# A change to a kernel

A Trainium2 kernel in raw Bass. Each change is traced through the code before it is run; then its result is given, and at the end why.

## The inputs

From the reference program:

~~~python
D_MODEL = 1024
BATCH = 1
SEQ = 1024
DEPTH = 1
DEC_BATCH = 8
DEC_SEQ = 1
PAST_LEN = 8192
PAGE_SIZE = 128
F32 = jnp.float32
EPS = 1e-6
CHUNK = 64
H_GLA = 6
DK_GLA = 32
DV_GLA = 64
GLA_RANK = 16
GLA_TAU = 16.0
H_DN = 6
DK_DN = 64
DV_DN = 64
CONV_W = 4
CONV_DIM = H_DN * (2 * DK_DN + DV_DN)
H_HG = 4
DK_HG = 64
DV_HG = 64
MIX = H_GLA * DV_GLA + H_DN * DV_DN + H_HG * DV_HG
IN_SIZES = (H_GLA * DK_GLA, H_GLA * DK_GLA, H_GLA * DV_GLA, GLA_RANK, H_GLA * DV_GLA,
            CONV_DIM, H_DN, H_DN, H_DN * DV_DN,
            H_HG * DK_HG, H_HG * DK_HG, H_HG * DV_HG, H_HG * DV_HG)
IN_COLS = 2 * H_GLA * DK_GLA + 2 * H_GLA * DV_GLA + GLA_RANK + CONV_DIM + 2 * H_DN + H_DN * DV_DN + 2 * H_HG * DK_HG + 2 * H_HG * DV_HG
N_GROUPS = 4
EXP_PER_GROUP = 8
N_EXPERTS = N_GROUPS * EXP_PER_GROUP
TOP_K = 2
D_FF_EXPERT = 256
kernel_name = 'hybrid_gla_gdn_hgrn2_hmoe_step'
~~~

The reference program's inputs, by name, type and shape:

~~~text
x_prompt: float32 [1, 1024, 1024]
x_sample: float32 [8, 1, 1024]
state_gla: float32 [1, 8, 6, 32, 64]
state_dn: float32 [1, 8, 6, 64, 64]
state_conv: float32 [1, 8, 3, 1152]
state_hgrn: float32 [1, 8, 4, 64, 64]
norm1_g: float32 [1, 1024]
w_in: float32 [1, 1024, 3740]
gla_wa2: float32 [1, 16, 192]
gla_ba: float32 [1, 192]
gla_norm_g: float32 [1, 64]
dn_conv_w: float32 [1, 4, 1152]
dn_a_log: float32 [1, 6]
dn_dt_bias: float32 [1, 6]
dn_norm_g: float32 [1, 64]
hg_lb_logits: float32 [1, 256]
hg_norm_g: float32 [1, 64]
w_out: float32 [1, 1024, 1024]
norm2_g: float32 [1, 1024]
router_g_w: float32 [1, 1024, 4]
router_g_b: float32 [1, 4]
router_e_w: float32 [1, 1024, 32]
router_e_b: float32 [1, 32]
exp_w1: float32 [1, 32, 1024, 256]
exp_w3: float32 [1, 32, 1024, 256]
exp_w2: float32 [1, 32, 256, 1024]
final_norm_g: float32 [1024]
~~~

## The kernel

This version passes the check below. Parts that the changes do not touch are left out, as marked.

~~~python
from contextlib import ExitStack
import math
import concourse.bass as bass
from concourse import mybir
ALU = mybir.AluOpType
ACT = mybir.ActivationFunctionType
AX = mybir.AxisListType.X
F32 = mybir.dt.float32
I32 = mybir.dt.int32
P = 128
D = 1024
KC = D // P
# ... lines 13 to 15 left out
NTT = NT + 1
# ... lines 17 to 28 left out
def place_experts():
    quads, first, second, rank_of = [], {}, {}, []
    ranks = {"H": 0, "M": N4, "L": N4 + N3}
    def rows(*parts):
        q, at = len(quads), 0
        quads.append([])
        for n, width in parts:
            quads[q].append((at, width, n))
            (first if width == 64 and n not in first else second)[n] = q * 128 + at
# ... lines 38 to 50 left out
    return quads, first, second, rank_of
# ... lines 52 to 55 left out
EARLY = NTT - 1
# ... lines 57 to 61 left out
KEPT = (32, NTT, NTT, 4 * NTT, 4 * N_EXP)
# ... lines 63 to 72 left out
NU = len(CHUNKS)
# ... lines 74 to 89 left out
def shape_constants():
# ... lines 91 to 95 left out
    for n in range(LEVELS):
        s = 1 << n
        second = (t // s) % 2 == 1
        same = (j // (2 * s)) == (i // (2 * s))
        mid = (t // (2 * s)) * 2 * s + s - 1
        q_part = second[None, :] & (j > mid[None, :]) & (j <= i)
        k_part = ~second[None, :] & (j > i) & (j <= mid[None, :])
        f.append((q_part | k_part).astype(float))
        if n < LEVELS - 1:
            upper = same & second[None, :] & ~second[:, None]
            upper_block.append(np.tile(upper[0:64, 0:64], (2, 1)))
            lower_block.append(np.tile(upper.T[0:64, 0:64], (2, 1)))
    f += [j <= i, j > i, np.ones((P, P)), -(i > j).astype(float)]
    f.append(np.broadcast_to(np.arange(P)[None, :], (P, P)))
    f.append(np.arange(P)[:, None] // 32 == np.arange(4 * 64)[None, :] // 64)
    f.append(np.arange(P)[:, None] // 64 == np.arange(2 * 64)[None, :] // 64)
# ... lines 112 to 117 left out
    f.append((j % 64) == np.arange(64)[None, :])
    row = np.repeat(2 * (t[:, None] + P * np.array(SLOT_TILE)[None, :]), 2, 1) + np.arange(2 * NTT)[None, :] % 2 - NONE
    row[NS:, 2 * EARLY - 2:2 * EARLY] = 0
    f.append(row)
# ... lines 122 to 126 left out
C_ONES, C_NST, C_IOTA = C_SUF + P, C_SUF + 2 * P, C_SUF + 3 * P
C_M32, C_M64 = C_IOTA + P, C_IOTA + 3 * P
C_RANK = C_M64 + P
C_LEAD = C_RANK + 2 * P
C_ROW = C_LEAD + N_EXP
C_FOLD = C_ROW + 10
C_DST = C_FOLD + 64
NCONST = C_DST + 2 * NTT
NMASK = (2 * (LEVELS - 1) + 1) * 64
def one_table(nc):
    nc.scalar.preload_act_table_set("natural_log_exp_and_others")
def wait_earlier(eng, sem, tile, back, per=1, n=None):
    n = per if n is None else n
    if isinstance(tile, int):
        if tile >= back:
            eng.wait_ge(sem, (tile - back) * per + n)
    else:
        eng.wait_ge(sem, tile * per + (n - back * per))
def slot_of(t):
    return SLOT_TILE.index(t)
def pieces(ap, *sizes):
    ends = running(sizes)
    return [ap[:, e - n:e] for e, n in zip(ends, sizes)]
def running(sizes):
    return [sum(sizes[:n + 1]) for n in range(len(sizes))]
def spread(ap, n, dim=2):
    return ap.unsqueeze(dim).to_broadcast([P] + list(ap.shape[1:dim]) + [n] + list(ap.shape[dim:]))
# ... lines 154 to 176 stand in the diff
                 spread(t3(ohg, 4), 8, 3), ALU.mult)
    then(ins)
    return lambda d4: tt(t3(d4, 4), lg[:, :, 0:4], spread(mx, 4), ALU.subtract)
def look_up(v, then, n, words, oh, tabs, tmp, uw, uw_i, parts_i, parts):
    w = n * words
    for j in range(words):
        ins = v.tensor_tensor(t3(tmp[:, 32 * n * j:32 * n * j + 32 * n], 32), t3(oh, 32), spread(tabs[:, 32 * j:32 * j + 32], n, 1), ALU.mult)
    then(ins)
    then(v.tensor_reduce(uw, t3(tmp[:, 0:32 * w], 32), AX, ALU.add))
    then(v.tensor_copy(uw_i, uw))
    v.tensor_scalar(parts_i[:, 0:w], uw_i, PACK - 1, None, ALU.bitwise_and)
    then(v.tensor_scalar(parts_i[:, w:2 * w], uw_i, PACK.bit_length() - 1, None, ALU.logical_shift_right))
    then(v.tensor_copy(parts, parts_i))
COLUMNS = 8
def addresses(v, then, n, pos, parts, columns, addr_i, place_i, place, late=None):
    tt, ts, stt = v.tensor_tensor, v.tensor_scalar, v.scalar_tensor_tensor
    far, over, addr, step_up, past, idx, more, shift = pieces(columns, *[n] * COLUMNS)
    if late is None:
        first, second, cap32, ovb = pieces(parts, *[n] * 4)
    else:
        first, second, behind, cap32, ovb, n_early = pieces(parts, *[n] * 6)
    ts(far, pos, float(2 * TS), None, ALU.is_gt)
    tt(step_up, second, first, ALU.subtract)
    stt(over, cap32, float(TS), pos, ALU.mult, ALU.is_lt)
    tt(addr, first, pos, ALU.add)
    then(stt(idx, cap32, -float(TS), pos, ALU.mult, ALU.add))
    if late is not None:
# ... lines 204 to 206 left out
    if late is not None:
        stt(shift, behind, -1.0, more, ALU.add, ALU.mult)
    then(tt(addr, addr, step_up, ALU.add))
    if late is not None:
        v.tensor_reduce(late, more, AX, ALU.add)
# ... lines 212 to 219 left out
class stage_semaphores:
# ... lines 221 to 224 left out
    def semaphore(self, name):
        self.made.append(self.nc.alloc_semaphore(name=name))
        return self.made[-1]
    def __exit__(self, kind, value, trace):
        if kind is None:
# ... lines 230 to 232 left out
def build(nc, A, O):
    with ExitStack() as ctx:
        arena = ctx.enter_context(nc.sbuf_tensor("arena", [P, 53200], F32))
# ... lines 236 to 248 left out
        lg = take(NTT * 36)
# ... lines 250 to 252 left out
        with stage_semaphores(nc) as stage:
            trunk(nc, stage, A, O, lambda a, b: arena[:, a:b], take, psum, bank, const, masks, x2_d, h2_d, lg, rows_d, so_d)
        kept = arena[:, used[0] - sum(KEPT):used[0]]
        limit = used[0] - sum(KEPT)
        used[0] = mark
        with stage_semaphores(nc) as stage:
            experts(nc, stage, A, O, arena, take, bank, const, masks_f, x2_d, h2_d, lg, y2_d, kept)
        assert used[0] <= limit, (used[0], limit)
def trunk(nc, ctx, A, O, arena_cols, take, psum, bank, const, masks, x2_d, h2_d, lg, rows_d, so_d):
# ... lines 262 to 332 left out
    by_rank, best, second, d4, tabs = pieces(s_spare[:, 544 - sum(KEPT):544], *KEPT)
    by_rank = by_rank.bitcast(I32)
    iota = const[:, C_IOTA:C_IOTA + P]
    first_b, second_b = const[:, C_RANK:C_RANK + P], const[:, C_RANK + P:C_RANK + 2 * P]
    key_lead, lead_col, prow = const[:, C_LEAD:C_LEAD + N_EXP], const[:, C_ROW:C_ROW + 1], const[:, C_ROW + 1:C_ROW + 2]
    multiples, dst_f = const[:, C_ROW + 2:C_ROW + 10], const[:, C_DST:C_DST + 2 * NTT]
    lg3 = lg.rearrange("p (t n) -> p t n", n=36)
    e_oh, e_tmp = xc_flat[0][:, 0:512], xc_flat[0][:, 512:1024]
    e_S, e_scratch, e_total = pieces(val[0], 256, 352, 32)
    E2 = 2 * EARLY
    key_row, above, of_rank, ahead, ovT, ovT_b, ovT_p, ovm, e_cols = pieces(cv, 32, 32, 32, 32, P, P, P, 8, 6)
    e_pos, e_uw, e_uw_i, e_parts_i, e_parts, e_columns, e_addr_i, e_place_i, e_place = pieces(
# ... lines 345 to 374 left out
    oc_s, x2_s, h2_s, h2T_s, lg_s = x[R8, :], hT_flat[R8, :], x[R8, :], ng_s, lg[R8, 36 * slot_of(NT):36 * slot_of(NT) + 36]
    hT_s = gate_s
    ONCE = {"once_pe": ["xT_s_mm", "cw_mm", "s_oT_mm", "s_h2T_mm", "s_rt", "e_count_mm", "e_rank_mm", "e_tabs_mm"],
            "once_dve": ["hT_s", "cw", "s_conv", "s_cs", "s_ss", "s_gq", "s_rows", "s_state", "s_use", "s_pre", "s_out",
                         "s_oT", "s_strip", "s_strip", "s_x2", "s_h2", "s_h2T", "s_lg",
# ... lines 380 to 389 left out
    def done(eng, name, t, n=1, per=1):
        eng.wait_ge(step(name), (once[name][1] if name in once else t * per) + n)
# ... lines 392 to 395 left out
    def spot(t, k):
        return LAST_SPOT.get(k) if t == NT - 1 else k
    def have(eng, t, k):
        eng.wait_ge(step("unit_out"), unit_at(t, k) + 1)
    x_flat = A["x_prompt"].rearrange("b s d -> (b s) d")
    xs_flat = A["x_sample"].rearrange("b s d -> (b s) d")
    win_v = A["w_in"].rearrange("l (p c) n -> p (l c) n", c=KC)
    wout_v = A["w_out"].rearrange("l (p c) n -> p (l c) n", c=KC)
    stream = [("in", 0, k) for k in range(NU)]
    for t in range(NT):
        stream += [("in", t + 1, k) for k in range(5)] if t < NT - 1 else []
        stream += [("out", t - 1, m) for m in range(4)] if t else []
        stream += [("in", t + 1, k) for k in (range(5, NU) if t < NT - 2 else LAST_ORDER[5:])] if t < NT - 1 else []
    stream += [("out", NT - 1, m) for m in range(4)]
    def chunk(eng, kind, t, k):
        n = stream.index((kind, t, k))
        eng.wait_ge(step(f"w_in{n % RING}"), 16 * (n // RING + 1))
        return ring[n % RING]
    LIN_STEPS = [(dt, pair, half) for dt in range(4) for pair in range(len(DT_HEADS[dt]) // 2) for half in range(2)]
    LIN = len(LIN_STEPS)
    fill = [(1, 1)] * 3 + [(1, 0)] * 4
    order = []
    n = 0
    for level, (a, b) in enumerate(fill):
        order.append(("P", level))
        for _ in range(a):
            order.append(("lin", n))
            n += 1
# ... lines 424 to 429 stand in the diff
        if 0 < level < 6:
            order.append(("unit", level))
    assert n == LIN
    LOOP_UNIT = NU - 3
    def pair_of(n):
        return psum[:, 512 * n:512 * n + 1024].rearrange("p (b c) -> p b c", b=2)
    def halves(ap):
        return ap.rearrange("p (b c) -> p b c", b=2)
    def slot(h):
        return 3 * (h % 2) + h // 2
    def q_of(dt, rows=slice(0, P)):
        return qk2[rows, dt, :]
    def k_of(dt, rows=slice(0, P)):
        return qk2[rows, 4 + dt, :]
    C_BANKS = (7, 0, 1)
    def conv_rows(k):
        w, n = CHUNKS[k]
        return (raw_s[:, w - QKV0:w - QKV0 + n] if k < 5 else tok_s[:, w:w + n] if w < QKV0
                else tok_s[:, w - CONV:w - CONV + n])
    N_CONST, N_PARAM = 2, 21
    OUT_1, OUT_2, BACK = 5, 2, 16
    with nc.Block() as block:
        @block.sync
        def _(sp):
            pb = lambda ap, n=P: ap.partition_broadcast(n)
            def load_chunk(n):
                kind, t, k = stream[n]
                if n >= RING:
# ... lines 458 to 460 left out
                    elif wt == 0:
# ... lines 462 to 573 left out
        def _(pool):
# ... lines 575 to 580 left out
            def convolve(t):
# ... lines 582 to 590 left out
                part = conv_part if t else dqT
# ... lines 592 to 594 left out
                for i in range(1, 4):
                    done(pool, "tap", t, 2 * i - 1, 6)
                    g.tensor_tensor(part, *tap(i), ALU.mult).then_inc(step("tap"), 1)
                    done(pool, "tap", t, 2 * i, 6)
                    g.tensor_tensor(cv3, cv3, part, ALU.add).then_inc(step("tap" if i < 3 else "conv"), 1)
# ... lines 600 to 678 left out
        def _(act):
# ... lines 680 to 688 left out
            def evict(t, k):
# ... lines 690 to 698 left out
                elif k == 5:
# ... lines 700 to 704 left out
                elif k in (13, 14):
                    at = 0 if k == 13 else 384
                    ins = a(val[t % 2][:, at:at + n], src[:, 0:n], ACT.Copy)
                else:
                    if t:
                        if k in (6, 7, 11, 12):
                            done(act, "gc", t)
                        elif k in (8, 9):
                            done(act, "z", t)
                        elif k == 10:
# ... lines 715 to 721 left out
            def evict_at(t, k):
                if spot(t, k) is not None:
                    evict(t, spot(t, k))
# ... lines 725 to 780 left out
            def body(t):
# ... lines 782 to 867 left out
                for what, m in order:
                    if what == "P" and m:
# ... lines 870 to 872 left out
                    elif what == "lin":
# ... lines 874 to 877 left out
                    elif what == "unit":
                        if m % 2:
                            evict_at(n, LOOP_UNIT + m // 2)
                        elif m == 2 and last:
                            store_s()
                        elif m == 4:
# ... lines 884 to 930 left out
            def norm2(t):
                done(act, "x2", t)
                freed(act, "h2", t)
                freed(act, "lg", t)
# ... lines 935 to 1028 left out
        def _(dve):
# ... lines 1030 to 1032 left out
            v.memset(lg[:, 36 * slot_of(NT):36 * slot_of(NT) + 36], 0.0)
# ... lines 1034 to 1078 left out
                done(dve, "hk_exp", n)
                tt(hk[R, :], hk[R, :], oml[R, :], ALU.mult).then_inc(step("hk"), 1)
                if n:
                    done(dve, "conv", t)
                    ts(cv, cv, CLAMP, None, ALU.max).then_inc(step("cv"), 1)
                done(dve, "ge", n, 3, 3)
                tt(gc[R, 1024:1280], gc[R, 1024:1280], ge[R, 1024:1280], ALU.mult).then_inc(step("hqs"), 1)
            def body(t):
                n, late, last = t + 1, t > 0, t == NT - 1
                prep(n, slice(0, P), columns, bank[1][:, 0:192])
                if last:
                    have(dve, t, 7)
                    ts(gc[:, 0:384], columns(GG, 384), CLAMP, None, ALU.max).then_inc(step("gc_late"), 1)
                    put_oT_s()
                if not t:
                    decay_s()
                done(dve, "ce", t, 3, 3)
                freed(dve, "ks_mm", t)
                tt(dqT_flat, cv, ce, ALU.mult).then_inc(step("cs"), 1)
                if late:
                    residual(t - 1, 0)
                if last:
                    strips_out(0)
                done(dve, "linT_mm", t)
                cp(k_of(0), bank[2][:, 0:P])
                cp(k_of(1, slice(0, 64)), bank[2][0:64, P:2 * P])
# ... lines 1105 to 1110 stand in the diff
                    correct_s()
# ... lines 1112 to 1119 stand in the diff
                done(dve, "gam_exp", t)
                done(dve, "bk", t)
                by_slot = bk.rearrange("p (c b) -> p b c", b=2)
                for b in range(2):
                    ins = tt(h3(gt[:, 384 * b:384 * b + 384], P), h3(gt[:, 384 * b:384 * b + 384], P), bl(by_slot[:, b, :], P), ALU.mult)
                ins.then_inc(step("gtb"), 1)
                freed(dve, "kd", t)
                tt(exk, ex[:, LG_D:LG_B], bk, ALU.mult).then_inc(step("exk"), 1)
                if late:
                    residual(t - 1, 1)
                if last:
                    strips_out(1)
                if late:
                    norm2(t - 1)
                if not t:
                    update_s()
                done(dve, "a_mm", t)
                done(dve, "gtm", t)
                tt(halves(nm), pair_of(2)[:, :, 0:384], halves(gtm), ALU.mult).then_inc(step("nm"), 1)
                done(dve, "att_mm", t)
                done(dve, "gti", t)
                tt(halves(atd), pair_of(6)[:, :, 0:384], halves(gti), ALU.mult).then_inc(step("atd"), 1)
                if late:
                    put_h2T(t - 1)
                if last:
                    norm2_s()
                def scaled(dt):
                    R = slice(0, DT_ROWS[dt])
                    done(dve, "e_exp", t, dt + 1, 4)
                    done(dve, "q2", t)
                    e, q = E[dt % 2][R, :], q_of(dt, R)
                    freed(dve, "olin_mm", t)
                    tt(qs[R, dt * P:dt * P + P], e[:, 896:1024], q, ALU.mult)
                    ins = cp(el[R, dt:dt + 1], e[:, 1023:1024])
                    if dt == 0:
                        tt(near_z(zq[0][R, :]), near(e), near_qk(q), ALU.mult)
                        ins = tt(zq[0][R, 768:832], e[:, 448:512], q[:, 64:128], ALU.mult)
                    ins.then_inc(step("zs"), 1)
                if not t:
                    read_s()
                scaled(0)
                if not t:
                    scale_s()
                if late:
                    logits(t - 1)
                if last:
# ... lines 1166 to 1173 stand in the diff
                        if last and m == 7:
                            early_ranks()
                        if last and m == 9:
                            early_tables()
                        dt, pair, half = LIN_STEPS[m]
                        done(dve, "lin_mm", t, m + 1, LIN)
                        if m == 0:
                            dve.wait_ge(step("pool_const"), 2)
                        h = DT_HEADS[dt][2 * pair]
                        for j in range(4):
                            if j:
                                done(dve, "lin_put", t, 4 * m + j, 4 * LIN)
                            new = pair_of(6)[:, :, 64 * j:64 * j + 64]
                            if 4 * half + j == 6:
                                ins = cp(h3(att, P)[HALF[0], h:h + 2, 64:128], new[HALF[0], :, :])
                            else:
                                ins = v.copy_predicated(h3(att_b)[:, h:h + 2, :], b3(q_mask[4 * half + j], 2, 64), new)
                            ins.then_inc(step("lin_put"), 1)
                    elif what == "TU":
                        if m == 0:
                            done(dve, "p_mm", t, 1, 7)
                            done(dve, "tu_init", t)
                            done(dve, "nm", t)
                            freed(dve, "vn_mm", t)
                        elif m < 6:
                            done(dve, "tT_mm", t, m, 5)
                        elif t + 2 < NT:
# ... lines 1201 to 1239 left out
                v.tensor_reduce(sso, h3(sq2[:, 0:D]), AX, ALU.add).then_inc(step("sso0"), 1)
# ... lines 1241 to 1277 left out
            def logits(t):
                done(dve, "rt_mm", t)
                v.scalar_tensor_tensor(lg[:, 36 * slot_of(t):36 * slot_of(t) + 36],bank[7][:, 0:36], st2[:, 2:3], rb, ALU.mult, ALU.add).then_inc(step("lg"), 1)
            n_chain = [0]
            def then(ins):
                ins.then_inc(step("s_chain"), 1)
                n_chain[0] += 1
                dve.wait_ge(step("s_chain"), n_chain[0])
# ... lines 1286 to 1292 left out
                dve.wait_ge(step("s_states_in"), 48)
                then(cp(s_dec[R_DN, :], s_decay.to_broadcast([48, 64])))
                then(tt(s3, s3, over_v(s_dec), ALU.mult))
            def halve(R, out):
                n = 32
                while n > 1:
                    then(tt(tmp3[R, 0:n], tmp3[R, 0:n], tmp3[R, n:2 * n], ALU.add))
                    n //= 2
                return tt(out, tmp3[R, 0], tmp3[R, 1], ALU.add)
            def read_keys_s():
                then(tt(tmp3[R_DN], s3[R_DN], over_v(s_k[R_DN, :]), ALU.mult))
            def correct_s():
                then(halve(R_DN, ks_s))
                then(tt(s_val[R_DN, :], s_val[R_DN, :], ks_s, ALU.subtract))
                then(ts(s_val[R_DN, :], s_val[R_DN, :], s_beta, None, ALU.mult))
            def update_s():
                then(tt(tmp3, over_v(s_k), over_k(s_val), ALU.mult))
                tt(s3, s3, tmp3, ALU.add).then_inc(step("s_state"), 1)
                done(dve, "s_state", 0)
                then(tt(tmp3, s3, over_v(s_q), ALU.mult))
            def read_s():
                halve(slice(0, P), so).then_inc(step("s_use"), 1)
                done(dve, "s_use", 0)
                tt(so[R_HG, :], so[R_HG, :], gate_s[R_HG, :], ALU.mult).then_inc(step("s_pre"), 1)
            def scale_s():
                done(dve, "s_rso", 0, 3)
# ... lines 1319 to 1328 stand in the diff
                tt(t3(e_S[:, 32 * a:32 * b], 32), oh4[:, :, 0, :], oh4[:, :, 1, :], ALU.add)
                then(gap(d4[:, 4 * a:4 * b]))
            def early_total():
                v.tensor_reduce(e_total, e_S.rearrange("p (t e) -> p e t", e=32), AX, ALU.add).then_inc(step("e_total"), 1)
            F = slice(0, N_EXP)
            key_col, rank, cap, n_ov, ex_col, n_ex = (e_cols[F, n:n + 1] for n in range(6))
            def early_keys():
                done(dve, "e_count_mm", 0)
                v.scalar_tensor_tensor(key_row[F, :], bank[4][F, 32:64], 32.0, key_lead[F, :], ALU.mult, ALU.add)
                then(cp(n_ex, bank[4][F, 0:1]))
                then(v.scalar_tensor_tensor(key_col, n_ex, 32.0, lead_col[F, :], ALU.mult, ALU.add))
                ts(above[F, :], key_row[F, :], key_col, None, ALU.is_lt).then_inc(step("e_above"), 1)
                then(ts(ahead[F, :], key_row[F, :], key_col, None, ALU.is_gt))
                then(v.tensor_reduce(rank, ahead[F, :], AX, ALU.add))
                ts(cap, rank, float(N4), None, ALU.is_lt)
                then(ts(n_ov, rank, float(N4 + N3), None, ALU.is_lt))
                then(tt(cap, cap, n_ov, ALU.add))
                then(ts(cap, cap, float(TS), float(2 * TS), ALU.mult, ALU.add))
                then(tt(cap, n_ex, cap, ALU.subtract))
                then(ts(ovm[F, :], multiples[F, :], cap, None, ALU.is_lt))
                then(v.tensor_reduce(n_ov, ovm[F, :], AX, ALU.add))
                ts(ovT[F, :], ones[F, :], n_ov, None, ALU.mult)
                ts(ovT_b[F, :], ones[F, :], n_ov, -float(PACK), ALU.mult, ALU.mult)
                then(ts(ovT_p[F, :], ones[F, :], n_ov, float(PACK), ALU.mult, ALU.mult))
            def early_ranks():
                done(dve, "e_rank_mm", 0)
                then(ts(of_rank[F, :], bank[4][F, 64:96], prow[F, :], None, ALU.is_equal))
                then(tt(ahead[F, :], of_rank[F, :], iota[F, 0:32], ALU.mult))
                v.tensor_reduce(ex_col, ahead[F, :], AX, ALU.add).then_inc(step("e_rank"), 1)
# ... lines 1358 to 1362 left out
            def early_positions():
                half = EARLY // 2
                oh4 = e_oh.rearrange("p (t k e) -> p t k e", k=2, e=32)
                tmp4 = e_tmp.rearrange("p (t k e) -> p t k e", k=2, e=32)
                for b in range(2):
                    T4 = slice(half * b, half * b + half)
                    for k in range(2):
                        ins = tt(tmp4[:, T4, k, :], oh4[:, T4, k, :], t3(bank[4 + b][:, 384:512], 32), ALU.mult)
                then(ins)
                then(v.tensor_reduce(e_pos, t3(e_tmp, 32), AX, ALU.add))
                dve.sem_inc(step("e_pos"), 1)
            def early_hot():
                tile3, slot3 = t3(e_tile_hot, TAB), t3(e_slot_hot, P)
                then(tt(tile3, spread(iota[:, 0:TAB], E2, 1), spread(e_place[:, 0:E2], TAB), ALU.is_equal))
                tt(tile3, tile3, spread(dst_f[:, 0:E2], TAB), ALU.mult)
                for half in range(2):
                    N = slice(EARLY * half, EARLY * half + EARLY)
                    tt(slot3[:, N, :], spread(iota, EARLY, 1), spread(e_place[:, E2 + N.start:E2 + N.stop], P), ALU.is_equal
# ... lines 1381 to 1397 left out
            def tail_s():
# ... lines 1399 to 1402 left out
                v.scalar_tensor_tensor(lg_s, bank[4][R8, 300:336], st_s[R8, 2:3], rb[R8, :], ALU.mult, ALU.add).then_inc(step("s_lg"), 1)
# ... lines 1404 to 1445 left out
            v.tensor_reduce(ssd[R8, :], h3(ce[R8, 0:768]), AX, ALU.add).then_inc(step("s_ss"), 1)
# ... lines 1447 to 1466 left out
            done(dve, "lg", NT - 1)
        @block.tensor
        def _(pe):
# ... lines 1470 to 1481 left out
            def own_block(ap):
                return lambda h, b: ap[HALF[b], 64 * h:64 * h + 64]
            def diag_block(ap):
                return lambda h, b: ap[HALF[b], P * h + 64 * b:P * h + 64 * b + 64]
            def update_both(new_T, new_U):
                for n in range(H_DN):
                    for out, rows, swap in ((new_T, 1, 0), (new_U, 0, 1), (new_U, 1, 1), (new_T, 0, 0)):
                        h = slot(n ^ rows)
                        C = slice(64 * h, 64 * h + 64)
                        left, right = (pm, U_b) if swap else (U_b, pm)
                        ins = mm(out[HALF[rows if swap else 1 - rows], C], left[HALF[rows], C], right[HALF[rows], C],
                                 start=True, stop=True)
                        if n == H_DN - 1 and (out, rows) == (new_U, 1):
                            ins.then_inc(step("tU_mm"), 1)
                ins.then_inc(step("tT_mm"), 1)
            def blk(ap, h):
                return ap[:, slot(h) * P:slot(h) * P + P]
            def dn(ap, h):
                return ap[64 * (h % 2):64 * (h % 2) + 64, h // 2, :]
            def two_rows(out, left, right):
                for h in range(H_DN):
                    c = h // 2
                    ins = mm(out[h % 2][:, c * P:(c + 1) * P], dn(left, h), dn(right, h), start=True, stop=True)
                return ins
            def unit(t, k, part=None):
                if t >= NT or k is None:
# ... lines 1508 to 1514 stand in the diff
                        if t >= 2:
                            done(pe, "r0", t - 2)
                            done(pe, "oc_dn", t - 2)
                    if g >= 2:
                        pe.wait_ge(step("unit_out"), g - 1)
                if k < 5:
                    for j in range(n // P):
                        for c in range(KC):
# ... lines 1523 to 1531 stand in the diff
                if not k:
                    done(pe, "hT_s", 0)
                if k >= 3:
                    pe.wait_ge(step("s_fill"), k - 2)
                for c in range(KC):
                    for j in range(4):
                        ins = mm(bank[k % 3][32 * j:32 * j + NS, 0:n], hT_s[:, NS * c:NS * c + NS],
                                 w[:, c, n * j:n * j + n], start=(c == 0), stop=(c == KC - 1))
                ins.then_inc(step("s_unit"), 1)
            def turn_x(t):
                done(pe, "xn", t)
                if t:
                    pe.wait_ge(step("unit_out"), t * NU if t == 1 else t * NU)
                xv = x.rearrange("p (t c) -> p c t", c=KC)
                for c in range(KC):
                    ins = tr(bank[(4 if t else 6) + c // 4][:, (c % 4) * P:(c % 4 + 1) * P], xv[:, c, :], ident)
                ins.then_inc(step("xnT_mm"), 1)
            def low_rank_a(t):
                have(pe, t, 5)
                freed(pe, "oc_gla", t)
                if not t:
                    pe.wait_ge(step("s_fill"), NU)
                tr(bank[0][0:16, 0:P], columns(GA, 16), ident).then_inc(step("alT_mm"), 1)
            def low_rank_b(t):
                freed(pe, "s_dn0", t)
                done(pe, "alT", t + 1)
                mm(bank[1][:, 0:192], alT[0:16, :], wa2[0:16, :], start=True, stop=True).then_inc(step("z_mm"), 1)
            def body(t):
                n, late, last = t + 1, t > 0, t == NT - 1
                low_rank_a(t)
                if last:
                    unit(t, LATE[0])
                unit(n, spot(n, 0))
                low_rank_b(t)
                if last:
                    for k in LATE[1:]:
                        unit(t, k)
                unit(n, spot(n, 1))
                unit(n, spot(n, 2))
# ... lines 1571 to 1575 left out
                unit(n, spot(n, 3))
# ... lines 1577 to 1580 left out
                unit(n, spot(n, 4))
# ... lines 1582 to 1602 left out
                unit(n, spot(n, 5))
                unit(n, spot(n, 6))
                unit(n, spot(n, 7))
# ... lines 1606 to 1609 left out
                unit(n, spot(n, 8))
                unit(n, spot(n, 9))
                unit(n, spot(n, 10))
# ... lines 1613 to 1618 left out
                unit(n, spot(n, 11))
# ... lines 1620 to 1623 left out
                unit(n, spot(n, 12))
# ... lines 1625 to 1637 left out
                unit(n, spot(n, 13))
                done(pe, "nm", t)
                done(pe, "atd", t)
                for what, m in order:
                    if what == "P":
# ... lines 1643 to 1650 left out
                            done(pe, "tU", t, m, 7)
                        if m < 6:
                            ins = per_block(bank[2], diag_block(nm), own_block(T), m > 0)
                        else:
                            for h in range(H_DN):
                                C = slice(64 * h, 64 * h + 64)
                                ins = mm(bank[2][HALF[0], C], nm[HALF[0], P * h + 64:P * h + P], T[HALF[0], C],
                                         start=True, stop=True)
                        if m == 0:
                            ins = per_block(bank[3], own_block(T), diag_block(nm), True)
                        ins.then_inc(step("p_mm"), 1)
                        if m == 0 and late:
                            route(t - 1)
                        if m == 0 and last:
                            route_s()
                    elif what == "TU":
                        if not m:
                            continue
                        if m == 6 and t + 2 < NT:
                            turn_x(t + 2)
                        done(pe, "pm", t, m, 6)
                        done(pe, "tU", t, m, 7)
                        if m < 6:
                            update_both(bank[3], bank[2])
                        else:
                            for h in range(H_DN):
# ... lines 1677 to 1684 stand in the diff
                            if dt < 3:
                                sums(dt + 1)
                            done(pe, "zs", t)
                            done(pe, "zks", t, dt + 1, 4)
                        if m:
                            done(pe, "lin_put", t, 4 * m, 4 * LIN)
                        else:
                            freed(pe, "lg", t)
                        for j in range(4):
                            lvl = 4 * half + j
                            for b in range(1 if lvl == 6 else 2):
                                for i in range(2):
                                    _, row, K = head_place(DT_HEADS[dt][2 * pair + i])
                                    R = slice(row, row + K)
                                    left, right = (k_of(dt), q_of(dt)) if lvl == 7 else (zk[dt % 2], zq[dt % 2])
                                    at = 64 * b if lvl == 7 else 768 if lvl == 6 else 384 * b + 64 * lvl
                                    ins = mm(bank[6 + i][HALF[b], 64 * j:64 * j + 64], left[R, at:at + 64], right[R, at:at + 64],
                                             start=True, stop=True)
                        ins.then_inc(step("lin_mm"), 1)
                def key_values():
                    done(pe, "lin_put", t, 4 * LIN, 4 * LIN)
                    done(pe, "kdg", t)
                    for dt in range(4):
                        R, w, vcol = DT_ROWS[dt], DV * len(DT_HEADS[dt]), DV * DT_HEADS[dt][0]
                        o = bank[6][0:R, DT_VALS[dt]:DT_VALS[dt] + w] if dt < 3 else bank[7][:, 0:w]
                        ins = mm(o, kdg[:, DT_COLS[dt]:DT_COLS[dt] + R], val[t % 2][:, vcol:vcol + w], start=True, stop=True)
                    ins.then_inc(step("slin_mm"), 1)
# ... lines 1712 to 1717 left out
                elif last:
                    done(pe, "s_lg", 0)
# ... lines 1720 to 1770 left out
            def early_positions():
                half = EARLY // 2
                done(pe, "e_above", 0)
                for b in range(2):
                    o, at = bank[4 + b][:, 384:512], 32 * half * b
                    mm(o, cum, e_S[:, at:at + 128], start=True, stop=False, skip_group_check=True)
                    for i in range(half * (b + 1) - 1):
                        n = max(i + 1 - half * b, 0)
                        mm(o[:, 32 * n:128], ones, spread(e_S[:, 32 * i:32 * i + 32], half - n, 1), start=False,
# ... lines 1780 to 1791 left out
            def early_places():
# ... lines 1793 to 1795 left out
                for n in range(E2):
                    done(pe, "e_hot", 0, n // EARLY + 1)
# ... lines 1798 to 1862 left out
            for k in range(NU):
                unit(0, k)
# ... lines 1865 to 1885 left out
def experts(nc, ctx, A, O, arena, take, bank, const, masks_f, x2_d, h2_d, lg_flat, y2_d, kept):
# ... lines 1887 to 1889 left out
    iota = const[:, C_IOTA:C_IOTA + P]
    dst_f = const[:, C_DST:C_DST + 2 * NTT]
    lg = lg_flat.rearrange("p (t n) -> p t n", n=36)
# ... lines 1893 to 1907 left out
    X = [take(D) for _ in range(NX)]
# ... lines 1909 to 1915 left out
    T2 = 2 * NTT
# ... lines 1917 to 1919 left out
    OV = 64
    ov_exp_i = const[:, C_RANK:C_RANK + OV + 1].bitcast(I32)
    fs, eps, pgt, mx = pieces(const[:, C_M32:C_M32 + 4 * NTT + 1 + 2 * NTT], 4 * NTT, 1, NTT, NTT)
    by_rank, m1, m2, d4, tabs = pieces(kept, *KEPT)
# ... lines 1924 to 1929 left out
    oh, S, tmp, tile_hot, slot_hot, scratch, pos, uw, uw_i, parts_i, parts, columns, addr_i, place_i, place, late = pieces(
        xT_flat[1], 64, 32, 192, 2 * TAB, 2 * P, sum(PICK), 2, 6, 6, 12, 12, 2 * COLUMNS, 2, 4, 4, 1)
# ... lines 1932 to 1934 left out
    y2 = [flat[t // 2][:, 2048 * (t % 2):2048 * (t % 2) + 2048] for t in range(NTT)]
# ... lines 1936 to 1964 left out
    with nc.Block() as block:
# ... lines 1966 to 1975 left out
        @block.scalar
        def _(act):
            one_table(nc)
            act.wait_ge(step("d4"), 1)
            nc.scalar.activation(e4, d4, ACT.Exp).then_inc(step("e4"), 1)
            act.wait_ge(step("d12"), 1)
            nc.scalar.activation(m2, m2, ACT.Exp).then_inc(step("ed"), 1)
        @block.tensor
        def _(pe):
            mm = nc.tensor.matmul
            pe.wait_ge(step("S"), 1)
            mm(bank[5][:, 0:32], cum, S, start=False, stop=True, skip_group_check=True).then_inc(step("pos_mm"), 1)
            pe.wait_ge(step("hot"), 1)
            for n in range(2):
                ins = mm(bank[4][0:TAB, 0:P], tile_hot[:, TAB * n:TAB * n + TAB], slot_hot[:, P * n:P * n + P],
                         start=False, stop=(n == 1), skip_group_check=True)
            ins.then_inc(step("places_mm"), 1)
            mm(bank[6][:, 0:1], ones, late, start=True, stop=True).then_inc(step("late_mm"), 1)
            pe.wait_ge(step("places"), 1)
            mm(bank[5][:, 0:TILES], places[0:TAB, :], ident[0:TAB, 0:TILES], start=True, stop=True).then_inc(step("table_mm"), 1)
        @block.vector
        def _(dve):
            v = nc.vector
            tt, ts, red = v.tensor_tensor, v.tensor_scalar, v.tensor_reduce
            n = [0]
            def then(ins):
# ... lines 2002 to 2008 stand in the diff
            dve.wait_ge(step("pos_mm"), 1)
            then(tt(t3(tmp[:, 0:64], 32), t3(oh, 32), spread(bank[5][:, 0:32], 2, 1), ALU.mult))
            then(red(pos, t3(tmp[:, 0:64], 32), AX, ALU.add))
            addresses(v, then, 2, pos, parts, columns, addr_i, place_i, place, late)
            for j in range(2):
                v.scalar_tensor_tensor(tile_hot[:, TAB * j:TAB * j + TAB], iota[:, 0:TAB], place[:, j:j + 1],
                                       dst_f[:, 2 * EARLY + j:2 * EARLY + j + 1].to_broadcast([P, TAB]), ALU.is_equal, ALU.mult)
                ins = ts(slot_hot[:, P * j:P * j + P], iota, place[:, 2 + j:3 + j], None, ALU.is_equal)
            ins.then_inc(step("hot"), 1)
            tt(m2, m2, m1, ALU.subtract).then_inc(step("d12"), 1)
            v.memset(eps, EPS)
            dve.wait_ge(step("places_mm"), 1)
            v.tensor_copy(places[0:TAB, :], bank[4][0:TAB, 0:P]).then_inc(step("places"), 1)
            dve.wait_ge(step("late_mm"), 1)
            then(v.tensor_copy(ov_exp[:, OV - 1:OV], bank[6][:, 0:1]))
            dve.wait_ge(step("table_mm"), 1)
            then(ts(table_f, bank[5][:, 0:TILES], float(NONE), None, ALU.add))
            then(v.tensor_copy(table, table_f))
            then(ts(tokens, table, 1, None, ALU.logical_shift_right))
        AHEAD = 3
        def after(eng, name, q, back=0, per=1, n=None):
            wait_earlier(eng, step(name), q, back, per, n)
        @block.sync
        def _(sp):
            for u in range(2):
                sp.wait_ge(step(f"xg_in{u}"), 16)
# ... lines 2035 to 2099 left out
        def _(dve):
            v = nc.vector
            n_late = [0]
            def then(ins):
                ins.then_inc(step("late_chain"), 1)
                n_late[0] += 1
                dve.wait_ge(step("late_chain"), n_late[0])
            def overflow_table():
                any_late, n_early, steps = ov_exp[0:1, OV - 1:OV], ov_end[0:1, 31:32], iota[0:1, 0:OV - 1]
# ... lines 2109 to 2111 left out
                for b in range(OV // 8):
                    then(v.tensor_tensor(ov_le, spread(ov_end, 8, 1), spread(iota[:, 8 * b:8 * b + 8], 32), ALU.is_le))
                    then(v.tensor_reduce(ov_exp[:, 8 * b:8 * b + 8], ov_le, AX, ALU.add))
                at, sel = ov_at[0:1, 0:OV - 1], ov_sel[0:1, 0:OV - 1]
                then(v.tensor_scalar(sel, steps, n_early, None, ALU.is_ge))
                then(v.tensor_scalar(at, steps, n_early, -float(N_EXP), ALU.subtract, ALU.add))
                then(v.tensor_tensor(at, at, sel, ALU.mult))
                then(v.tensor_tensor(ov_exp[0:1, 0:OV - 1], ov_exp[0:1, 0:OV - 1], at, ALU.add))
                v.tensor_copy(ov_exp_i[0:1, 0:OV - 1], ov_exp[0:1, 0:OV - 1]).then_inc(step("ov_table"), 1)
            def gates():
                dve.wait_ge(step("e4"), 1)
                then(v.tensor_reduce(pgt, e4.rearrange("p (t k) -> p t k", k=4), AX, ALU.add))
                dve.wait_ge(step("ed"), 1)
                then(v.scalar_tensor_tensor(m1, m2, 1.0, pgt, ALU.add, ALU.mult))
                then(v.reciprocal(mx, m1))
                v.tensor_copy(gate_v[:, :, 0], mx)
                then(v.tensor_tensor(gate_v[:, :, 1], mx, m2, ALU.mult))
# ... lines 2129 to 2338 left out
        def _(act):
# ... lines 2340 to 2355 left out
            store(NTT - 1)
            for u in range(3):
                act.wait_ge(step(f"f_stored{u}"), 16 * (NTT // 3))
        @block.vector
        def _(dve):
# ... lines 2361 to 2386 left out
            for n in range(NTT):
# ... lines 2388 to 2390 left out
            normed(NTT - 1)
# ... lines 2392 to 2413 left out
~~~

## The check

Each version is built for the chip and then run in the instruction-level simulator with its race detector on. The run must end, and the outputs must be finite and agree with the reference within bounds. A version can fail by a data race, a semaphore race, a deadlock, NaN or inf, wrong values, a read of memory that it has not written, or a refusal by the build. The simulator fills memory that was never written with NaN and refuses most reads of bytes that still belong to an earlier tile.

## Change 1, to the kernel above

~~~diff
--- before.py
+++ after.py
@@ -154,23 +154,26 @@
 def t3(ap, k):
     return ap.rearrange("p (t k) -> p t k", k=k)
 PICK = (4, 8, 8, 8, 8, 1, 1)
-def pick_two(v, then, lg, iota, n, oh, best, second, scratch, tmp):
+def first_max(v, then, iota, n, out, ap, k, top, cand, mi):
+    c = t3(cand[:, 0:n * k], k)
+    then(v.tensor_reduce(top, ap, AX, ALU.max))
+    then(v.tensor_tensor(c, ap, spread(top, k), ALU.is_ge))
+    then(v.scalar_tensor_tensor(c, c, -64.0, spread(iota[:, 0:k], n, 1), ALU.mult, ALU.add))
+    then(v.tensor_reduce(mi, c, AX, ALU.min))
+    then(v.tensor_tensor(t3(out, k), c, spread(mi, k), ALU.is_equal))
+def pick_first(v, then, lg, iota, n, best, scratch, tmp):
     ohg, sel, cand, ohk0, ohk1, mx, mi = pieces(scratch, *[n * k for k in PICK])
     tt = v.tensor_tensor
-    def first_max(out, ap, k, top):
-        c = t3(cand[:, 0:n * k], k)
-        then(v.tensor_reduce(top, ap, AX, ALU.max))
-        then(tt(c, ap, spread(top, k), ALU.is_ge))
-        then(v.scalar_tensor_tensor(c, c, -64.0, spread(iota[:, 0:k], n, 1), ALU.mult, ALU.add))
-        then(v.tensor_reduce(mi, c, AX, ALU.min))
-        then(tt(t3(out, k), c, spread(mi, k), ALU.is_equal))
-    first_max(ohg, lg[:, :, 0:4], 4, mx)
+    first_max(v, then, iota, n, ohg, lg[:, :, 0:4], 4, mx, cand, mi)
     g4 = tmp[:, 0:n * 32].rearrange("p (t g e) -> p t g e", g=4, e=8)
     then(tt(g4, lg[:, :, 4:36].rearrange("p t (g e) -> p t g e", e=8), spread(t3(ohg, 4), 8, 3), ALU.mult))
     then(v.tensor_reduce(t3(sel, 8), tmp[:, 0:n * 32].rearrange("p (t g e) -> p t e g", g=4, e=8), AX, ALU.add))
-    first_max(ohk0, t3(sel, 8), 8, best)
+    first_max(v, then, iota, n, ohk0, t3(sel, 8), 8, best, cand, mi)
+def pick_second(v, then, lg, iota, n, oh, second, scratch):
+    ohg, sel, cand, ohk0, ohk1, mx, mi = pieces(scratch, *[n * k for k in PICK])
+    tt = v.tensor_tensor
     then(v.scalar_tensor_tensor(sel, ohk0, -1e30, sel, ALU.mult, ALU.add))
-    first_max(ohk1, t3(sel, 8), 8, second)
+    first_max(v, then, iota, n, ohk1, t3(sel, 8), 8, second, cand, mi)
     oh4 = oh.rearrange("p (t k e) -> p t k e", k=2, e=32)
     for k, ohk in enumerate((ohk0, ohk1)):
         ins = tt(oh4[:, :, k, :].rearrange("p t (g e) -> p t g e", e=8), spread(t3(ohk, 8), 4, 2),
@@ -424,6 +427,8 @@
         if not level:
             order.append(("unit", level))
         order.append(("TU", level))
+        if level and b:
+            order.append(("part", level))
         for _ in range(b):
             order.append(("lin", n))
             n += 1
@@ -1105,6 +1110,9 @@
                 cp(qk2[:, 6:8, :], h3(bank[2][:, 256:512], P)).then_inc(step("k2"), 1)
                 if not t:
                     read_keys_s()
+                if last:
+                    early_first(0, EARLY - 2)
+                    early_second(0, EARLY - 2)
                 done(dve, "sqd", t)
                 v.tensor_reduce(ssd, h3(ce[:, 0:768]), AX, ALU.add).then_inc(step("ssd"), 1)
                 if not t:
@@ -1112,8 +1120,6 @@
                 done(dve, "ssd", t)
                 dve.wait_ge(step("qe0"), 1)
                 ts(qe[:, 6:12], ssd[:, 0:6], DV * DK_DN * EPS, DV * DK_DN * EPS * EPS, ALU.mult, ALU.add).then_inc(step("qe"), 1)
-                if last:
-                    early_pick(0, EARLY - 2)
                 done(dve, "rs", t, 2, 2)
                 done(dve, "beta", n)
                 tt(bk, rk2, beta, ALU.mult).then_inc(step("bk"), 1)
@@ -1166,8 +1172,10 @@
                     tail_s()
                 for what, m in order:
                     if what == "lin":
+                        if last and m == 0:
+                            early_first(EARLY - 2, EARLY)
                         if last and m == 4:
-                            early_pick(EARLY - 2, EARLY)
+                            early_second(EARLY - 2, EARLY)
                             early_total()
                         if last and m == 6:
                             early_keys()
@@ -1319,10 +1327,12 @@
                 v.memset(gate_s[R_HG, :], 1.0)
                 then(v.scalar_tensor_tensor(so, so, st_s[:, 2:3], ng_s, ALU.mult, ALU.mult))
                 tt(so, so, gate_s, ALU.mult).then_inc(step("s_out"), 1)
-            def early_pick(a, b):
+            def early_first(a, b):
+                pick_first(v, then, lg3[:, a:b, :], iota, b - a, best[:, a:b], e_scratch[:, 0:sum(PICK) * (b - a)], e_tmp)
+            def early_second(a, b):
                 scratch = e_scratch[:, 0:sum(PICK) * (b - a)]
                 oh = e_oh[:, 64 * a:64 * b]
-                gap = pick_two(v, then, lg3[:, a:b, :], iota, b - a, oh, best[:, a:b], second[:, a:b], scratch, e_tmp)
+                gap = pick_second(v, then, lg3[:, a:b, :], iota, b - a, oh, second[:, a:b], scratch)
                 oh4 = oh.rearrange("p (t k e) -> p t k e", k=2, e=32)
                 if b == EARLY:
                     then(ts(oh4[:, b - a - 1, :, :], oh4[:, b - a - 1, :, :], cum[:, NS - 1:NS], None, ALU.mult))
@@ -1508,7 +1518,8 @@
                     return
                 n, b, g = CHUNKS[k][1], bank[4 + unit_at(t, k) % 2], unit_at(t, k)
                 w = ring[stream.index(("in", t, k)) % RING]
-                if part != 1:
+                part = part or (0, KC)
+                if part[0] == 0:
                     chunk(pe, "in", t, k)
                     if k == 0:
                         done(pe, "hT", t)
@@ -1523,9 +1534,9 @@
                             ins = mm(b[:, j * P:(j + 1) * P], w[:, c, j * P:(j + 1) * P], hT[:, c, :],
                                      start=(c == 0), stop=(c == KC - 1))
                 else:
-                    for c in range(KC) if part is None else range(4 * part, 4 * part + 4):
+                    for c in range(*part):
                         ins = mm(b[:, 0:n], hT[:, c, :], w[:, c, 0:n], start=(c == 0), stop=(c == KC - 1))
-                if part != 0:
+                if part[1] == KC:
                     ins.then_inc(step("unit_done"), 1)
             def unit_s(k):
                 n, w = CHUNKS[k][1] // 4, ring[k % RING]
@@ -1677,8 +1688,13 @@
                                 C = slice(64 * h, 64 * h + 64)
                                 ins = mm(bank[3][HALF[0], C], pm[HALF[0], C], U_b[HALF[0], C], start=True, stop=True)
                             ins.then_inc(step("tU_mm"), 1)
-                    elif what == "unit":
-                        unit(n, spot(n, LOOP_UNIT + m // 2), m % 2)
+                    elif what in ("unit", "part"):
+                        lo, hi = KC // 2 * (m % 2), KC // 2 * (m % 2) + KC // 2
+                        if what == "part":
+                            hi -= KC // 4
+                        elif ("part", m) in order:
+                            lo += KC // 4
+                        unit(n, spot(n, LOOP_UNIT + m // 2), (lo, hi))
                     else:
                         dt, pair, half = LIN_STEPS[m]
                         if (pair, half) == (0, 0):
@@ -2002,7 +2018,8 @@
                 ins.then_inc(step("r_chain"), 1)
                 n[0] += 1
                 dve.wait_ge(step("r_chain"), n[0])
-            gap = pick_two(v, then, lg[:, EARLY:NTT, :], iota, 1, oh, m1[:, EARLY:NTT], m2[:, EARLY:NTT], scratch, tmp)
+            pick_first(v, then, lg[:, EARLY:NTT, :], iota, 1, m1[:, EARLY:NTT], scratch, tmp)
+            gap = pick_second(v, then, lg[:, EARLY:NTT, :], iota, 1, oh, m2[:, EARLY:NTT], scratch)
             tt(S, oh[:, 0:32], oh[:, 32:64], ALU.add).then_inc(step("S"), 1)
             gap(d4[:, 4 * EARLY:4 * NTT]).then_inc(step("d4"), 1)
             look_up(v, then, 2, 3, oh, tabs, tmp, uw, uw_i, parts_i, parts)
~~~

### Trace

1. The hunks in order.
- Helpers: `first_max` becomes module level and takes `cand, mi`; `pick_two` splits into `pick_first` and `pick_second`, which share `scratch`.
- `order`: adds `("part", level)` after TU when `level and b`.
- DVE body: `early_first` and `early_second(0, EARLY - 2)` move ahead of the `sqd` wait; the old `early_pick` after `qe` goes.
- DVE lin loop: `early_first(EARLY - 2, EARLY)` at m == 0, `early_second` at m == 4.
- `early_pick` splits into two functions over `e_scratch`, `e_oh`, `e_tmp`, `best`, `second`, `lg3`.
- PE `unit`: `part` becomes a range of c; banks 4 and 5, semaphore `unit_done`.
- PE loop: ranges for "unit" and "part".
- `experts`: calls both halves back to back.

2. Helpers. Is any operand lost in the split? `pick_first` writes `ohg`, `sel`, `ohk0`, `mx`, and `best`. `pick_second` cuts the same `pieces(scratch, ...)`, so it reads `sel` and `ohk0` at the same columns, and its `gap` closure reads `mx` and `ohg` at the same columns. `tmp` is dead after `sel` is summed. Each `first_max` instruction goes through `then`, which increments and waits. The order is the old one. In `experts` the calls are adjacent, with n = 1 and 38 columns of scratch, so that hunk is equivalent.

3. `order`. `fill` is (1,1) three times, then (1,0) four times. Level 0 gives P0, lin 0, unit 0, TU0, lin 1, with no part since level is 0. Level 1 gives P1, lin 2, TU1, part 1, lin 3, unit 1. Level 2 gives P2, lin 4, TU2, part 2, lin 5, unit 2. Levels 3 to 5 give P, lin, TU, unit; level 6 gives no unit. That is 3·2 + 4 = 10 lins. The heads are 6 GLA plus 4 HG, five pairs times two halves, so LIN = 10 and the assert holds.

4. PE ranges with KC = 8. Unit 0: (0,4). Part 1: lo 4, hi 8 − 2, so (4,6). Unit 1: ("part", 1) is in `order`, so (6,8). Part 2: (0,2); unit 2: (2,4); unit 3: (4,8). Units 4 and 5: (0,4) and (4,8). Each unit covers c = 0..7 once. `start` falls on c = 0, `stop` on c = 7, and `unit_done` increments only where `part[1] == KC`, once per unit. The chunk wait runs where `part[0] == 0`: unit 0, part 2, unit 4. Whole calls get (0, 8), so the k < 5 branch still increments.

5. Can part 2 deadlock by starting earlier? It is unit g = that of LOOP_UNIT + 1 and waits `unit_out` ≥ g − 1, so units through g − 2, which is LOOP_UNIT − 1, must be evicted. ACT evicts LOOP_UNIT at ("unit", 1), and earlier ones before that. Part 2 comes after unit 1 on PE, so nothing later is needed. The bank is 4 + unit_at % 2, and while a split group is open none of the lin, P and TU steps between writes it: the lin products go to 6 and 7, those of P and TU to 2 and 3. The open group keeps its own bank, so no other `first_mm` clears its bits. For t = NT − 1, `unit` returns at once. DVE handles "lin" and "TU" and passes over "part"; ACT's printed branches also name their kinds. Closed on the printed lines.

6. Moved pick of slots 0..5 in the last body, t = 7. SEQ 1024 gives eight prompt tiles, so EARLY = 8 and NTT = 9. Lost predecessors are the waits on `sqd`, `ssd` and `qe0`. Do those protect the buffers? `e_scratch`, `e_oh` and `e_tmp` sit in `val[0]` and `xc_flat[0]`. Tile 7 uses `val[1]` by `val[t % 2]`. The last printed PE reader of `val[0]` is `key_values` of t = 6, and `done(dve, "linT_mm", t)` comes before the new place; the Trainium skill's tensor-engine page says matmuls complete in program order, so that reader is finished. The prep wait on `conv` for tile 7 likewise follows earlier convolutions. `lg` slots 0..5 were written in earlier bodies with many DVE waits since. Scratch is 38·6 = 228 columns of 352. No printed access conflicts, although some users of `xc` are left out.

7. Pick of slots 6 and 7 at m == 0. Which tiles are they? `early_second` multiplies slot b − a − 1 of the last group by `cum[:, NS - 1:NS]`, and `row[NS:, 2 * EARLY - 2:2 * EARLY] = 0` blanks the same slot, 7, above NS rows. So slot 7 is the sample tile, `slot_of(NT)`, and `lg_s` is `lg[R8, 36 * 7:36 * 7 + 36]`. Slot 6 is tile 6, written by `logits(t - 1)` in this same body.

8. Who orders the `lg_s` write before the read? `tail_s` finishes, in its printed part, with `v.scalar_tensor_tensor(lg_s, ...).then_inc(step("s_lg"), 1)`. The next body lines are `for what, m in order:`; `order` starts ("P", 0), for which DVE has no printed branch, then ("lin", 0). The new `if last and m == 0: early_first(EARLY - 2, EARLY)` stands before `done(dve, "lin_mm", t, m + 1, LIN)`. Its first instruction is `v.tensor_reduce(top, ap, AX, ALU.max)` with `ap = lg3[:, 6:8, 0:4]`, on all partitions, R8 of slot 7 included.

9. Does an own-engine wait lie between? `then` waits after its instruction, not before, and the printed `s_lg` write is not passed to `then`. `done(pe, "s_lg", 0)` is a wait on PE. Old placement at m == 4: by then DVE had passed `lin_put` waits on increments from its own instructions issued after `lg_s`, for example `done(dve, "lin_put", t, 4 * m + j, ...)` for m = 0..3. Those ordered the write. At m == 0 none has been issued.

10. Is DVE queue order enough? The Trainium skill's vector-engine page says that the drain does not make a same-engine read-after-write safe and that a tail written by one op was read stale by the next. The kernel behaves likewise, chaining its picks through `then` and waiting `done(dve, "s_state", 0)` after its own write. So the write of `lg_s` and the read by `tensor_reduce` are adjacent and unordered in the printed lines. Lines just after `tail_s`'s printed write are left out, so a wait there cannot be excluded.

11. Scratch between m == 0 and m == 4. `e_scratch` columns 0..75 hold `sel` and `ohk0`; the printed lin and TU work writes `att`, `att_b` and TU state, not `val[0]`. This closes.

12. Weighing. Ranges, counts and buffers hold. The remaining fault is the read of `lg` slot 7 directly behind its own write, met on every schedule in the last body, with no semaphore between. The forecast is a data race on `lg`, qualified by the omitted end of `tail_s`.

Verdict before the run: it fails with a data race (chance of passing: 24 in 100).

### Result

The version failed with a data race.

~~~text
RaceCondition: Single-core race (core 0)
READ(arena) without proper synchronization with prior op WRITE(arena) which is DVE instruction #1005, but this READ is only synchronized with DVE instructions through #1004.
Prior Instruction I-4718 : DVE TensorScalarPtr wait:S[setup]>=1 out=[dt.float32@arena_set+2680:[[53200, 8], [1, 36]]] in=[dt.float32@psum_set+2348:[[4096, 8], [1, 36]], dt.float32@arena_set+48512:[[53200, 8], [1, 1]], dt.float32@arena_set+6502:[[53200, 8], [1, 36]]] op0=AluOpType.mult reverse0=False op1=AluOpType.add reverse1=False apply_transpose=False is_tensor_scalar_addr=False is_scalar_tensor_tensor=True is_tensor_tensor_scan=False negate_second_output=False  update:S[once_dve]++1
Current Instruction I-4719 : DVE TensorReduce out=[dt.float32@arena_set+19056:[[53200, 128], [1, 2]]] in=[dt.float32@arena_set+2644:[[53200, 128], [36, 2], [1, 4]]] op=AluOpType.max axis=AxisListType.X  update:S[s_chain]++1
~~~

## Trying a fix

Steps 8 to 10 found this fault. WRITE #1005 (I-4718, [1, 36] at arena_set+2680, once_dve++1) is `lg_s`; READ I-4719, the reduce at +2644 with step 36, reaches it one slot on but is covered only through #1004. The first pick needs the missing `s_lg` wait.

~~~diff
--- before.py
+++ after.py
@@ -1174,4 +1174,5 @@
                     if what == "lin":
                         if last and m == 0:
+                            done(dve, "s_lg", 0)
                             early_first(EARLY - 2, EARLY)
                         if last and m == 4:
~~~

The wait counts the increment carried by the `lg_s` write itself, so the reduce starts after that write has landed. DVE has already issued it, so the wait cannot deadlock, and no count changes. The pick stays at m == 0. The moved pick of slots 0 to 5 was already passed in program order; the remaining risk is a second fault in the later lin steps or in the split unit groups, which the first message may have hidden. Chance of passing: 90 in 100.

The patched version passed the check.

The run confirms that the missing order was the wait on `s_lg` and that no second fault lay behind it in this check; the patched version was not run on a chip. The patch cures the fault: the read now waits for the write's own increment. It adds no order beyond that and gives up no part of the change. The same wait directly after the call `tail_s()` would also serve.

## Why change 1 failed

The Trainium skill's vector-engine page gives the rule: the automatic drain after each DVE op does not make a same-engine read-after-write safe; here the read needs a wait or an explicit drain. That page measured stale reads on trn2, so a chip could read stale logits too (this pair was not run there). Before the change the pick ran at m == 4, behind waits on `lin_put` increments made by DVE instructions later than the write; those waits, meant for other data, covered `lg_s`.

The trace in hindsight. The forecast was right. One detail of step 2 is false: the `gap` closure reads `mx` and `lg[:, :, 0:4]`, not `ohg`; `ohg` is read by the `tt` into `oh4` inside `pick_second`. Both `mx` and `ohg` are still read at the columns that `pick_first` wrote, so the conclusion of step 2 stands. Steps 7 to 10 decided it. Recounted: the sum of `PICK` is 38, 38·6 = 228 of 352, there are ten lins, and each unit covers c = 0..7 once. Step 10 left one doubt, the omitted end of `tail_s`; the message settles it, since the read directly follows the write and no wait covers it. Step 6 also rested on left-out users of `xc_flat`. The patched version keeps that move, so the check found no conflict there; it settles nothing about the chip.

To carry over. When a DVE read is moved earlier, list the semaphore waits it used to sit behind, even those meant for other data. Then check that one still covers the last DVE write to the same bytes, because queue order alone does not.
